# A change to a kernel

A Trainium2 kernel in raw Bass. Each change is traced through the code before it is run; then its result is given, and at the end why.

## The inputs

From the reference program:

~~~python
D_MODEL = 1024
BATCH = 1
SEQ = 256
DEPTH = 2
N_A_LAYERS = DEPTH // 2
N_B_LAYERS = DEPTH - N_A_LAYERS
RET_HEADS = 4
RET_QK_DIM = D_MODEL // RET_HEADS
RET_V_DIM = 2 * RET_QK_DIM
RET_CHUNK = 128
RET_THETA = 10000.0
RET_IN_WIDTH = 2 * RET_HEADS * RET_QK_DIM + 2 * RET_HEADS * RET_V_DIM
DIFF_HEADS = 8
DIFF_HEAD_DIM = D_MODEL // (2 * DIFF_HEADS)
DIFF_V_DIM = 2 * DIFF_HEAD_DIM
ROPE_THETA = 500000.0
ROPE_DIM = DIFF_HEAD_DIM // 4
Q_BLOCK = 128
PEER_HEADS = 8
PEER_N_KEYS = 128
PEER_N_EXPERTS = PEER_N_KEYS * PEER_N_KEYS
PEER_KEY_DIM = 256
PEER_TOPK = 16
PEER_CHUNK = 128
DN_ALPHA = (2 * DEPTH) ** 0.25
DN_BETA = (8 * DEPTH) ** -0.25
LN_EPS = 1e-5
DEPTH_2 = 1
CHUNK = 64
D_A = D_MODEL // 2
N_A = 64
H_A = D_A // N_A
LORA_W = max(32, int(round(1.8 * D_A ** 0.5 / 32)) * 32)
LORA_A = max(32, int(round(1.8 * D_A ** 0.5 / 32)) * 32)
LORA_G = max(32, int(round(0.6 * D_A ** 0.8 / 32)) * 32)
LNX_EPS = 64e-5
D_B = D_MODEL // 2
HD_B = 64
def setup_inputs(seed=0):
    out = dict(first_inputs(seed))
    for name, value in second_inputs(seed + 1).items():
        if name != "x":
            out[name + "_2"] = value
    return out
def setup_inputs(seed=0):
    import zlib
    import numpy as np
    out = dict(_drawn_inputs(seed))
    spreads = {}
    factors = {'diff_subln_g': 6.605,
     'rwkv_w_up_2': 8.0,
     'rwkv_a0_2': 5.395,
     'rwkv_k_k_2': 4.751,
     'rwkv_k_a_2': 3.59,
     'rwkv_lnx_g_2': 4.011,
     'rwkv_lnx_b_2': 8.0,
     'fox_q_norm_2': 7.01,
     'fox_k_norm_2': 7.829,
     'ffn2_norm_2': 3.04}
    for name, (base, spread) in spreads.items():
        noise = np.random.default_rng([zlib.crc32(name.encode()), seed]).standard_normal(out[name].shape)
        drawn = base * np.exp(spread * noise) if base else spread * noise
        out[name] = __import__('jax').numpy.asarray(drawn.astype(out[name].dtype))
    for name, factor in factors.items():
        out[name] = (out[name] * factor).astype(out[name].dtype)
    return out
~~~

## The kernel

This version passes the check below. Parts that the changes do not touch are left out, as marked.

~~~python
import math
from contextlib import ExitStack
import numpy as np
import concourse.bass as bass
from concourse import mybir
F32 = mybir.dt.float32
U32 = mybir.dt.uint32
FR = mybir.dt.float32r
ALU = mybir.AluOpType
ACT = mybir.ActivationFunctionType
AX = mybir.AxisListType.X
T = 256
DM = 1024
UNIT = 1024
NR = 4
NH = 3
ALPHA = 4.0 ** 0.25
LN_EPS = 1e-5
LNX_EPS = 64e-5
RMS_EPS = 1e-6
NEG = -1e30
ACT_ONEHOTS = 3
LAM_INIT = 0.8 - 0.6 * math.exp(-0.3)
COLS = {}
# ... lines 25 to 29 left out
NCOL = _n
CON = {}
_n = 0
for _name, _w in (("ident", 128), ("iota", 128), ("causal", 256), ("dcos", 16), ("dsin", 16), ("mhalf", 8),
                  ("bdones", 128), ("eye2", 64)):
    CON[_name] = _n
    _n += _w
NCON = _n
RT = 512 + 512 + 4 * 384
MK = 64 * 9
class Queue:
    def __init__(self, sem, chain):
        self.sem, self.chain = sem, chain
        self.n = 0
        self.ops = []
        self.free = False
    def put(self, fn, waits, sig=True):
        waits = list(waits)
        if self.chain and self.n and not self.free:
            waits.append((self.sem, self.n))
        if sig:
            self.n += 1
        self.ops.append((waits, fn, self.sem if sig else None))
        return (self.sem, self.n)
    def emit(self, eng):
        seen = {}
        for waits, fn, sem in self.ops:
            for s, v in waits:
                if seen.get(s.name, 0) < v:
                    seen[s.name] = v
                    eng.wait_ge(s, v)
            ins = fn(eng)
            if sem is not None:
                ins.then_inc(sem, 1)
class Elem(Queue):
    def tt(self, out, a, b, op, *w):
        return self.put(lambda e: e.tensor_tensor(out, a, b, op), w)
    def ts(self, out, a, s1, s2, op0, op1, *w):
        if s2 is None:
            return self.put(lambda e: e.tensor_scalar(out, a, s1, None, op0), w)
        return self.put(lambda e: e.tensor_scalar(out, a, s1, s2, op0, op1), w)
    def stt(self, out, a, s, b, op0, op1, *w):
        return self.put(lambda e: e.scalar_tensor_tensor(out=out, in0=a, scalar=s, in1=b, op0=op0, op1=op1), w)
    def copy(self, out, a, *w):
        return self.put(lambda e: e.tensor_copy(out, a), w)
    def set(self, out, v, *w):
        return self.put(lambda e: e.memset(out, v), w)
    def red(self, out, a, op, *w):
        return self.put(lambda e: e.tensor_reduce(out, a, AX, op), w)
    def recip(self, out, a, *w):
        return self.put(lambda e: e.reciprocal(out, a), w)
    def bn(self, out, a, *w):
        return self.put(lambda e: e.bn_stats(out, a), w)
    def bna(self, out, a, *w):
        return self.put(lambda e: e.bn_aggr(out, a), w)
    def max8(self, out, a, *w):
        return self.put(lambda e: e.max(out, a), w)
    def idx8(self, out, m, a, *w):
        return self.put(lambda e: e.max_index(out, m, a), w)
    def rep8(self, out, m, a, *w):
        return self.put(lambda e: e.match_replace(out, m, a, -3e38), w)
    def scan(self, out, a, b, *w):
        return self.put(lambda e: e.tensor_tensor_scan(out, a, b, 0.0, ALU.mult, ALU.add), w)
class Scalar(Queue):
    def act(self, out, a, f, *w, bias=0.0, scale=1.0, acc=None):
        if acc is None:
            return self.put(lambda e: e.activation(out, a, f, bias=bias, scale=scale), w)
        return self.put(lambda e: e.activation(out, a, f, bias=bias, scale=scale, accum_out=acc), w)
    def copy(self, out, a, *w):
        return self.put(lambda e: e.activation(out, a, ACT.Copy), w)
class Tensor(Queue):
    def mark(self):
        return (self.sem, self.n)
    def mm(self, out, l, r, start, stop, *w, sig=False):
        return self.put(lambda e: e.matmul(out, l, r, start=start, stop=stop), w, sig)
    def tr(self, out, a, ident, *w, sig=False):
        return self.put(lambda e: e.transpose(out, a, ident), w, sig)
class Bank:
    def __init__(self, t):
        self.ap = t[:, :]
        self.free = ()
def b3(ap, shape, at):
    return ap.unsqueeze(at).broadcast_to(shape)
def program(nc, A, out, stop=99):
    ctx = ExitStack()
    with ctx:
        def sb(name, n):
            return ctx.enter_context(nc.sbuf_tensor(name, [128, n], F32))
        def sem(name):
            return ctx.enter_context(nc.semaphore(name))
        def both(name, n):
            at = -(-nc.sbuf_base // 32) * 32
            t = sb(name, n)
            return t, nc.alloc_sbuf_tensor_at(name + "_r", [128, n], FR, offset=at)
        def sbr(name, n):
            return ctx.enter_context(nc.sbuf_tensor(name, [128, n], FR))
        W, WF = both("W", 32768)
# ... lines 127 to 134 left out
        small = sb("small", 128)
        selT = sb("selT", 768)
        nselt = sb("nsel", 256)
        nsel = nselt[:, :]
        oht, ohr = both("oht", 2048)
        xT = xTr[:, :].rearrange("p (c t) -> p c t", c=8)
        x = xt[:, :].rearrange("p (a d) -> p a d", a=2)
        banks = [Bank(ctx.enter_context(nc.psum_tensor(f"ps{i}", [128, 512], F32))) for i in range(8)]
        PE = Tensor(sem("s_pe"), False)
        DV = Elem(sem("s_dve"), True)
        PL = Elem(sem("s_pool"), True)
        AC = Scalar(sem("s_act"), True)
        def C(name, w=None):
            o = CON[name]
            return con[:, o:o + (w or {"ident": 128, "iota": 128, "causal": 256, "dcos": 16, "dsin": 16,
                                       "mhalf": 8, "bdones": 128, "eye2": 64}[name])]
        ident = C("ident")
        def pc(name, i=0, rows=slice(0, 128)):
            return col[rows, COLS[name] + i:COLS[name] + i + 1]
        top = [0]
        def alloc(n, at=None):
            if at is not None:
                top[0] = at
            o = top[0]
            top[0] += n
            assert top[0] <= 32768, top[0]
            return W[:, o:o + n]
        def parts(chunks):
            o = top[0]
            alloc(chunks * 512)
            return WF[:, o:o + chunks * 512].rearrange("p (c t) -> p c t", c=chunks)
        nb = [0]
        pool = [list(range(8))]
        def bank():
            b = banks[pool[0][nb[0] % len(pool[0])]]
            nb[0] += 1
            return b
        def weave(parts):
            parts = [[g, list(p), 0] for g, p in parts]
            whole, at = pool[0], nb[0]
            while parts:
                for q in list(parts):
                    pool[0], nb[0] = q[1], q[2]
                    if next(q[0], "end") == "end":
                        parts.remove(q)
                    q[2] = nb[0]
            pool[0], nb[0] = whole, at
# ... lines 182 to 184 left out
        def load(pairs, *w):
            s = load_sems[nl[0]]
            nl[0] += 1
            for i, (o, a) in enumerate(pairs):
                def go(e, o=o, a=a):
                    e.dma_start(o, a).then_inc(s, 16)
                PL.ops.append((list(w) if i == 0 else [], go, None))
            return (s, 16 * len(pairs))
        sem_ring = [sem(f"s_w{i}") for i in range(NR)]
        tiles = []
        released = []
        plan = []
        sub = [DV]
        done = {}
        used = {}
        def as32(ap):
            return ap.bitcast(F32)
        def arrive(i):
            return (sem_ring[i % NR], 16 * (i // NR + 1))
        def split(i):
            if i in done or i >= len(plan) or plan[i][1]:
                return
            n = sum(not raw for _, raw in plan[:i]) % NH
            r, h, l = ring[i % NR][:, :], hi[n][:, :], lo[n][:, :]
            t = AC.copy(h, r, arrive(i), *([used[n]] if n in used else []))
            q = sub[0]
            t = q.tt(l, r, as32(h), ALU.subtract, t)
            released[i] = t
            done[i] = (n, t)
# ... lines 214 to 227 left out
        def to_T(src, nchunk, dst, waits):
            toks = []
            for c in range(0, nchunk, 2):
                b = bank()
                k = 0
                for j in range(2):
                    for tt in range(2):
                        t = PE.tr(b.ap[:, j * 256 + tt * 128:j * 256 + tt * 128 + 128], src(tt, c + j), ident,
                                  *(list(waits) + list(b.free) if k == 0 else []), sig=k == 3)
                        k += 1
# ... lines 238 to 242 left out
        def to_parts(src, nchunk, dst, waits, gain=None):
            for c in range(0, nchunk, 2):
                b = bank()
                k = 0
                for j in range(2):
                    for tt in range(2):
                        t = PE.tr(b.ap[:, j * 256 + tt * 128:j * 256 + tt * 128 + 128], src(tt, c + j), ident,
                                  *(list(waits) + list(b.free) if k == 0 else []), sig=k == 3)
                        k += 1
                pv = b.ap.rearrange("p (j t) -> p j t", j=2)
                if gain is None:
                    e = AC.copy(dst[:, c:c + 2, 0:256], pv, t)
                    e = DV.tt(dst[:, c:c + 2, 256:512], pv, as32(dst[:, c:c + 2, 0:256]), ALU.subtract, e)
                else:
                    for j in range(2):
                        e = AC.act(dst[:, c + j, 0:256], pv[:, j, :], ACT.Identity, t, scale=pc(gain, c + j))
                    for j in range(2):
                        e = DV.stt(dst[:, c + j, 256:512], pv[:, j, :], pc(gain, c + j),
                                   as32(dst[:, c + j, 0:256]), ALU.mult, ALU.subtract, e)
                b.free = (e,)
            return [e]
        def mat_t(src, waits):
            n, (h, l), arr = take(src)
            b = bank()
            for k in range(8):
                PE.mm(b.ap, h[:, k * 128:k * 128 + 128], xT[:, k, :], k == 0, False,
                      *((arr, *waits, *b.free) if k == 0 else ()))
                tok = PE.mm(b.ap[:, 0:256], l[:, k * 128:k * 128 + 128], xT[:, k, 0:256], False, k == 7, sig=k == 7)
            used[n] = tok
            return b, tok
        HS = [oht[:, 0:256], oht[:, 256:512]]
# ... lines 274 to 276 left out
        def halves(out, b, tok, *w):
            u = hn[0] % 2
            hn[0] += 1
            t = AC.copy(hs[u], b.ap[:, 256:512], tok, *hs_used[u])
            t = DV.tt(out, b.ap[:, 0:256], hs[u], ALU.add, t, *w)
            hs_used[u] = (t,)
            b.free = (t,)
            return t
        def mat_n(srcs, waits):
            bs = [bank(), bank()]
            for q, src in enumerate(srcs):
                n, (h, l), arr = take(src)
# ... lines 289 to 301 left out
        def mat_out(srcs, lhs, waits, prep=None):
            bs = [bank() for _ in range(4)]
            n_ = len(srcs)
            pt = prep(0) if prep else None
# ... lines 306 to 330 left out
        def rsqrt(outp, inp, n, scale, eps, *w):
            t = DV.ts(outp, inp, scale, eps, ALU.mult, ALU.add, *w)
            mh = C("mhalf", 1)
            shp = list(outp.shape)
            return PL.tt(outp, outp, mh.broadcast_to(shp) if len(shp) == 2 else b3(mh, shp, 1), ALU.pow, t)
        def layer_norm(bs, tok, gbtok):
            for tt in range(2):
# ... lines 338 to 345 left out
            for tt in range(2):
                DV.ts(x[:, tt, :], x[:, tt, :], rs_mv[:, tt, 0:1], rs_r[:, tt:tt + 1], ALU.subtract, ALU.mult, t)
                DV.tt(x[:, tt, :], x[:, tt, :], gbt[:, 0:1024], ALU.mult, gbtok)
                t = DV.tt(x[:, tt, :], x[:, tt, :], gbt[:, 1024:2048], ALU.add)
            return t
        def rms(xs, xtok):
            for tt in range(2):
                t = AC.act(xs[:, tt, :], x[:, tt, :], ACT.Square, xtok, acc=rs_s[:, tt:tt + 1])
            t = rsqrt(rs_r, rs_s, 2, 1.0 / DM, RMS_EPS, t)
            for tt in range(2):
                t = DV.ts(xs[:, tt, :], x[:, tt, :], rs_r[:, tt:tt + 1], None, ALU.mult, None, t)
            return t
        def gb_load(i, *w):
            return load([(gbt[:, 0:1024], prow(2 * i, 1024)), (gbt[:, 1024:2048], prow(2 * i + 1, 1024))], *w)
        def prow(r, n):
            return A["prow"][r:r + 1, 0:n].broadcast_to([128, n])
        def flow():
# ... lines 363 to 366 left out
            def retention(xtok):
                CS, SC = tabs[:, 0:512], tabs[:, 512:1024]
# ... lines 369 to 378 left out
                ptok = None
                for h in range(4):
                    for z in range(2):
                        for j in range(2):
                            b, t = mat_t(A["ret_qk"][(h * 2 + z) * 2 + j], xtok)
                            halves(xq[z][:, j * 256:j * 256 + 256], b, t)
                        DV.tt(m1, xq[z], CS, ALU.mult, ldr)
                        DV.tt(m2, xq[z], SC, ALU.mult)
                        DV.tt(qk[z][:, 0:256], m1[:, 0:256], m1[:, 256:512], ALU.subtract)
                        qt = DV.tt(qk[z][:, 256:512], m2[:, 0:256], m2[:, 256:512], ALU.add)
                    bs, t = mat_n([A["ret_vg"][h * 8 + j] for j in range(4)], xtok)
                    for tt in range(2):
                        vt = AC.copy(v[tt], bs[tt].ap, t)
                        bs[tt].free = (vt,)
                    b = bank()
                    q, k = qk
                    for c in range(2):
                        PE.mm(b.ap[:, 0:256], k[:, c * 256:c * 256 + 128], q[:, c * 256:c * 256 + 256], c == 0, c == 1,
                              *((qt, *b.free) if c == 0 else ()))
                    for c in range(2):
                        t = PE.mm(b.ap[:, 256:384], k[:, c * 256 + 128:c * 256 + 256], q[:, c * 256 + 128:c * 256 + 256],
                                  c == 0, c == 1, sig=c == 1)
                    st_t = DV.tt(sT, b.ap[:, 0:384], masks[:, h, :], ALU.mult, t)
                    b.free = (st_t,)
                    bs, t = mat_n([A["ret_vg"][h * 8 + 4 + j] for j in range(4)], xtok)
                    for tt in range(2):
                        gt = AC.act(sg[tt], bs[tt].ap, ACT.Silu, t, *([ptok] if ptok else []))
                        bs[tt].free = (gt,)
                    ys = [bank(), bank()]
                    PE.mm(ys[0].ap, sT[:, 0:128], v[0], True, True, st_t, vt, *ys[0].free)
                    PE.mm(ys[1].ap, sT[:, 128:256], v[0], True, False, *ys[1].free)
                    t = PE.mm(ys[1].ap, sT[:, 256:384], v[1], False, True, sig=True)
                    for tt in range(2):
                        DV.bn(st[:, tt * 6:tt * 6 + 6], ys[tt].ap, t)
                        DV.bna(mv[:, tt * 2:tt * 2 + 2], st[:, tt * 6:tt * 6 + 6])
                    mvv = mv.rearrange("p (a s) -> p a s", a=2)
                    r = rsqrt(rr, mvv[:, :, 1], 2, 1.0, LN_EPS)
                    for tt in range(2):
                        d = DV.ts(yn[tt], ys[tt].ap, mv[:, tt * 2:tt * 2 + 1], rr[:, tt:tt + 1], ALU.subtract, ALU.mult, r)
                        ys[tt].free = (d,)
                        ptok = DV.tt(yn[tt], yn[tt], sg[tt], ALU.mult, gt)
                    if h == 3:
                        gbtok = gb_load(0, gt)
                    yt = to_parts(lambda tt, c: yn[tt][:, c * 128:c * 128 + 128], 4, ygT[:, h * 4:h * 4 + 4, :], [ptok])
                bs, t = mat_out([A["ret_out"][i] for i in range(16)], lambda k: ygT[:, k, :], yt)
                return layer_norm(bs, t, gbtok)
            xn = retention(xtok)
            def peer_flow(l, xn, gbi):
                xtok = to_parts(lambda tt, c: x[:, tt, c * 128:c * 128 + 128], 8, xT, [xn])
                Wv = W[:, :].rearrange("p (a t) -> p a t", t=256)
                A0 = 64
                qT = alloc(4096, A0 * 256).rearrange("p (c t) -> p c t", c=16)
                sc = [alloc(2048) for _ in range(2)]
                scw = alloc(2048)
                cand = alloc(2048)
                cw = alloc(256)
                s16 = alloc(256)
                i16f = alloc(256)
                topv, ev = alloc(128), alloc(128)
                jf = [alloc(128) for _ in range(2)]
                ssum, rinv = alloc(8), alloc(8)
                picks = [[alloc(128) for _ in range(3)] for _ in range(2)]
                i16u, posu, ju = alloc(256).bitcast(U32), alloc(128).bitcast(U32), alloc(128).bitcast(U32)
                for i in range(16):
                    b, t = mat_t(A["peer_q"][l * 16 + i], xtok)
                    qt = halves(qT[:, i, :], b, t)
                kt = [take(A["peer_k"][l * 2 + j], True) for j in range(2)]
                for tt in range(2):
                    for g in range(4):
                        b = bank()
                        for j in range(4):
                            hp = g * 4 + j
                            at = (hp % 8) * 128
                            t = PE.mm(b.ap[:, j * 128:j * 128 + 128], qT[:, hp, tt * 128:tt * 128 + 128],
                                      kt[hp // 8][1][:, at:at + 128], True, True,
                                      *((qt, kt[hp // 8][2], *b.free) if j == 0 else ()), sig=j == 3)
                        e = AC.copy(sc[tt][:, g * 512:g * 512 + 512], b.ap, t)
                        b.free = (e,)
                for i, _, _ in kt:
                    released[i] = t
                sctok = e
                ut = [oht[:, 512:768], oht[:, 768:1024]]
                utt = [(), ()]
                late = []
                def u_unit(i):
                    b, t = mat_t(A["peer_u"][l * 128 + i], xtok)
                    t = halves(ut[i % 2], b, t, *utt[i % 2])
                    e = gelu()
                    late.append((i, t))
                    return e
                def gelu():
                    e = None
                    if late:
                        i, t = late.pop()
                        e = AC.act(Wv[:, i, :], ut[i % 2], ACT.Gelu_apprx_tanh, t)
                        utt[i % 2] = (e,)
                    return e
                res = {}
                def topk():
                    for tt in range(2):
                        s = sc[tt].rearrange("p (c n) -> p c n", c=16)
                        sw = scw.rearrange("p (c n) -> p c n", c=16)
                        for c in range(16):
                            o = c * 16
                            DV.max8(s16[:, o:o + 8], s[:, c, :], sctok)
                            DV.idx8(i16u[:, o:o + 8], s16[:, o:o + 8], s[:, c, :])
                            DV.rep8(sw[:, c, :], s16[:, o:o + 8], s[:, c, :])
                            yield
                            DV.max8(s16[:, o + 8:o + 16], sw[:, c, :])
                            DV.idx8(i16u[:, o + 8:o + 16], s16[:, o + 8:o + 16], sw[:, c, :])
                            yield
                        DV.copy(i16f, i16u)
                        yield
                        sv = s16.rearrange("p (h z n) -> p h z n", h=8, z=2)
                        iv = i16f.rearrange("p (h z n) -> p h z n", h=8, z=2)
                        c4 = cand.rearrange("p (h i j) -> p h i j", h=8, i=16)
                        for h in range(8):
                            DV.tt(c4[:, h], b3(sv[:, h, 0, :], [128, 16, 16], 2), b3(sv[:, h, 1, :], [128, 16, 16], 1), ALU.add)
                            if h % 2:
                                yield
                        for h in range(8):
                            ch = cand[:, h * 256:h * 256 + 256]
                            o = h * 16
                            DV.max8(topv[:, o:o + 8], ch)
                            DV.idx8(posu[:, o:o + 8], topv[:, o:o + 8], ch)
                            DV.rep8(cw, topv[:, o:o + 8], ch)
                            yield
                            DV.max8(topv[:, o + 8:o + 16], cw)
                            DV.idx8(posu[:, o + 8:o + 16], topv[:, o + 8:o + 16], cw)
                            yield
                        tv = topv.rearrange("p (h k) -> p h k", h=8)
                        e3 = ev.rearrange("p (h k) -> p h k", h=8)
                        t = DV.tt(e3, tv, tv[:, :, 0:1].broadcast_to([128, 8, 16]), ALU.subtract)
                        t = AC.act(ev, ev, ACT.Exp, t)
                        yield
                        DV.red(ssum, e3, ALU.add, t)
                        DV.recip(rinv, ssum)
                        DV.tt(picks[tt][2].rearrange("p (h k) -> p h k", h=8), e3, b3(rinv, [128, 8, 16], 2), ALU.mult)
                        for z in range(2):
                            if z == 0:
                                DV.ts(ju, posu, 4, None, ALU.logical_shift_right, None)
                            else:
                                DV.ts(ju, posu, 15, None, ALU.bitwise_and, None)
                            DV.copy(jf[z], ju)
                            yield
                            eq = cand.rearrange("p (k j) -> p k j", j=16)
                            DV.tt(eq, b3(jf[z], [128, 128, 16], 2), b3(C("iota")[:, 0:16], [128, 128, 16], 1), ALU.is_equal)
                            yield
                            for h in range(8):
                                eh = eq[:, h * 16:h * 16 + 16, :]
                                DV.tt(eh, eh, b3(iv[:, h, z, :], [128, 16, 16], 1), ALU.mult)
                                if h % 2:
                                    yield
                            res["topk"] = DV.red(picks[tt][z], eq, ALU.add)
                            yield
                steps = topk()
                for i in range(64):
                    for _ in range(3):
                        next(steps, None)
                    u_unit(i)
                assert next(steps, "end") == "end"
                sv3 = selT[:, :].rearrange("p (z t) -> p z t", z=3)
                for tt in range(2):
                    b = bank()
                    for z in range(3):
                        t = PE.tr(b.ap[:, z * 128:z * 128 + 128], picks[tt][z], ident,
                                  *((res["topk"], *b.free) if z == 0 else ()), sig=z == 2)
                    DV.copy(sv3[:, :, tt * 128:tt * 128 + 128],
                            b.ap[:, 0:384].rearrange("p (z t) -> p z t", z=3), t)
                    selt = DV.ts(nsel[:, tt * 128:tt * 128 + 128], b.ap[:, 0:128], -1.0, None, ALU.mult, None)
                    b.free = (selt,)
                for i in range(64, 128):
                    u_unit(i)
                e = gelu()
                oh = [z[:, q * 1024:q * 1024 + 1024].rearrange("p (s z n) -> p s z n", s=4, z=2)
                      for z in (oht[:, :], xTt[:, :]) for q in range(2)]
                iota = C("iota")
                DV.free = True
                oused = [(e, PE.mark())] * 4
                prods = {}
                for g in range(64 + 2):
                    if g < 64:
                        p = g % 4
                        for s in range(4):
                            tk = g * 4 + s
                            tb = DV.ts(oh[p][:, s, 1, :], iota, sv3[:, 1, tk:tk + 1], sv3[:, 2, tk:tk + 1],
                                       ALU.is_equal, ALU.mult, selt, *oused[p])
                            if s < ACT_ONEHOTS:
                                ta = AC.act(oh[p][:, s, 0, :], iota, ACT.Abs, selt, *oused[p], bias=nsel[:, tk:tk + 1])
                                ta = AC.act(oh[p][:, s, 0, :], oh[p][:, s, 0, :], ACT.Relu, bias=1.0, scale=-1.0)
                            else:
                                tb = DV.ts(oh[p][:, s, 0, :], iota, sv3[:, 0, tk:tk + 1], None, ALU.is_equal, None)
                        b = bank()
                        for s in range(4):
                            t = PE.mm(b.ap[:, s * 128:s * 128 + 128], oh[p][:, s, 1, :], oh[p][:, s, 0, :], True, True,
                                      *((ta, tb, *b.free) if s == 0 else ()), sig=s == 3)
                        oused[p] = (t,)
                        prods[g] = (b, t)
                    if g >= 2:
                        b, t = prods[g - 2]
                        wg = Wv[:, :, (g - 2) * 4:(g - 2) * 4 + 4]
                        gt = DV.tt(wg, wg, b.ap.rearrange("p (s a) -> p a s", s=4), ALU.mult, t, e)
                        b.free = (gt,)
                gbtok = gb_load(gbi, prods[63][1])
                ohp = ohr[:, :].rearrange("p (s t) -> p s t", s=4)
                prep_used.clear()
                AC.free = True
                def prep(k):
                    v = ohp[:, k % 4, :]
                    t = AC.copy(v[:, 0:256], Wv[:, k, :], gt, *([prep_used[k % 4]] if k >= 4 else [prods[63][1]]))
                    return DV.tt(v[:, 256:512], Wv[:, k, :], as32(v[:, 0:256]), ALU.subtract, t)
                bs, t = mat_out([A["peer_v"][l * 128 + i] for i in range(128)], lambda k: ohp[:, k % 4, :], [gt], prep)
                DV.free = False
                AC.free = False
                return layer_norm(bs, t, gbtok)
            if stop > 1:
                xn = peer_flow(0, xn, 1)
            def softmax(b, kw, mask, s, p, mx, ss, t, *w):
                bv = b.ap.rearrange("p (m k) -> p m k", m=2)[:, :, 0:kw]
                d = DV.tt(s[:, :, 0:kw], bv, b3(mask, [128, 2, kw], 1), ALU.add, t, *w)
                b.free = (d,)
                DV.red(mx, s[:, :, 0:kw], ALU.max)
                d = DV.ts(mx, mx, -0.125, None, ALU.mult, None)
                for m in range(2):
                    a = AC.act(p[:, m, 0:kw], s[:, m, 0:kw], ACT.Exp, d, bias=mx[:, m:m + 1], scale=0.125,
                               acc=ss[:, m:m + 1])
                return a
            def diff(xn, gbi):
                lamt = alloc(256, 0)
                lp = alloc(128)
                ls = alloc(8)
                sub = alloc(128)
                lt = load([(lamt, prow(12, 256)), (sub, prow(11, 128))], xn)
                xtok = to_parts(lambda tt, c: x[:, tt, c * 128:c * 128 + 128], 8, xT, [xn])
                lv = lamt.rearrange("p (a b n) -> p a b n", a=2, b=2)
                DV.tt(lp.rearrange("p (a n) -> p a n", a=2), lv[:, :, 0, :], lv[:, :, 1, :], ALU.mult, lt)
                d = DV.red(ls[:, 0:2], lp.rearrange("p (a n) -> p a n", a=2), ALU.add)
                a = AC.act(ls[:, 2:4], ls[:, 0:2], ACT.Exp, d)
                DV.tt(ls[:, 4:5], ls[:, 3:4], ls[:, 2:3], ALU.subtract, a)
                nlam_t = DV.ts(ls[:, 5:6], ls[:, 4:5], -LAM_INIT, None, ALU.add, None)
                nlam = ls[:, 5:6]
                nat = [alloc(2048).rearrange("p (a d) -> p a d", a=2) for _ in range(3)]
# ... lines 621 to 650 left out
                def heads(tt, h0, ob):
# ... lines 652 to 657 left out
                    for h in range(h0, h0 + 4):
                        b = bank()
                        t = PE.mm(b.ap[:, 0:kw], qT[0:64, h, tt * 128:tt * 128 + 128], kT[0:64, h, 0:kw], True, True,
                                  *qkt, *b.free, sig=True)
# ... lines 662 to 667 left out
                        DV.tt(ss[:, 3:4], ss[:, 3:4], nlam, ALU.mult)
                        DV.ts(at[:, 0:kw], p[:, 0, 0:kw], ss[:, 2:3], None, ALU.mult, None, *trt)
                        d = DV.stt(at[:, 0:kw], p[:, 1, 0:kw], ss[:, 3:4], at[:, 0:kw], ALU.mult, ALU.add)
                        b = bank()
                        for kb in range(tt + 1):
                            t = PE.tr(b.ap[:, kb * 128:kb * 128 + 128], at[:, kb * 128:kb * 128 + 128], ident,
                                      *((d, *b.free) if kb == 0 else ()), sig=kb == tt)
                        trt = (t,)
# ... lines 676 to 689 left out
                for tt in range(2):
                    ov = o[:, tt, :].rearrange("p (h d) -> p h d", h=8)
                    DV.tt(sq[:, tt, :], o[:, tt, :], o[:, tt, :], ALU.mult, oc)
                    DV.red(rr[:, tt, :], sq[:, tt, :].rearrange("p (h d) -> p h d", h=8), ALU.add)
                    t = rsqrt(rr[:, tt, :], rr[:, tt, :], 8, 1.0 / 128, LN_EPS)
                    DV.tt(ov, ov, b3(rr[:, tt, :], [128, 8, 128], 2), ALU.mult, t)
                    t = DV.stt(ov, ov, 1.0 - LAM_INIT, b3(sub, [128, 8, 128], 1), ALU.mult, ALU.mult)
                oT = parts(8)
                tk = to_parts(lambda tt, c: o[:, tt, c * 128:c * 128 + 128], 8, oT, [t])
# ... lines 699 to 711 left out
                def cut(i, d):
                    a = AC.copy(hid[:, i, 0:256], t2[i % 2], d)
                    return DV.tt(hid[:, i, 256:512], t2[i % 2], as32(hid[:, i, 0:256]), ALU.subtract, a)
# ... lines 715 to 735 left out
            def mixer(xn):
# ... lines 737 to 739 left out
                BD = [alloc(2048, 0 if i == 0 else None).rearrange("p (u n) -> p u n", u=16) for i in range(5)]
                bon, gT, eL = alloc(1024), alloc(1024), alloc(1024)
                base = top[0]
                P = alloc(14 * 256).rearrange("p (c t) -> p c t", c=14)
                U = [alloc(514).rearrange("p (c t) -> p c t", c=2) for _ in range(2)]
# ... lines 745 to 749 left out
                FOX = 32768 - 3072
                assert top[0] <= FOX
                fnat.append(alloc(1024, FOX).rearrange("p (a d) -> p a d", a=2))
                fqT = alloc(1024).rearrange("p (c t) -> p c t", c=4)
                fkT = alloc(1024).rearrange("p (c t) -> p c t", c=4)
                mkp = eL[:, 0:MK]
                hs[:] = [tmp[:, 512:768], tmp[:, 768:1024]]
                nrm, wf = selT[:, 0:128], selT[:, 128:192]
                fz = [oht[0:8, 1536:1792], oht[0:8, 1792:2048], selT[0:8, 192:448], selT[0:8, 448:704]]
                c4 = lambda z: z.rearrange("p (c t) -> p c t", c=4)
                ldu = load([(upt[0:64, :], A["wup"]), (gpt[0:96, :], A["gup"])])
                fl = load([(nrm[:, 0:64], prow(9, 64)), (nrm[:, 64:128], prow(10, 64)), (wf, A["in_f"])])
                for i in range(5):
                    zt = PL.set(BD[i], 0.0, *xtok)
                for i in range(2):
                    zu = DV.set(U[i][:, :, 0:1], 0.0, *xtok)
                zr = DV.set(rst, 1.0)
                zr = DV.set(rst.rearrange("p (u t) -> p u t", u=16)[:, :, 0:1], 0.0)
                ut = [None, None]
                res = {}
                g4 = lambda z, g: z[:, g * 512:g * 512 + 512]
                un = lambda z, i: z[:, i * 128:i * 128 + 128]
                def rwkv():
# ... lines 773 to 786 left out
                    for c in range(0, 4, 2):
                        b = bank()
                        for j in range(2):
                            t = PE.mm(b.ap[:, j * 256:j * 256 + 256], upt[0:32, (c + j) * 128:(c + j) * 128 + 128],
# ... lines 791 to 793 left out
                        b.free = (e,)
                        b = bank()
                        for j in range(2):
                            t = PE.mm(b.ap[:, j * 256:j * 256 + 256], upt[32:64, (c + j) * 128:(c + j) * 128 + 128],
# ... lines 798 to 800 left out
                        b.free = (e,)
                        b = bank()
                        for j in range(2):
                            t = PE.mm(b.ap[:, j * 256:j * 256 + 256], gpt[0:96, (c + j) * 128:(c + j) * 128 + 128],
                                      P[0:96, 13, :], True, True, *(b.free if j == 0 else ()), sig=j == 1)
                        e = AC.copy(c4(gT)[:, c:c + 2, :], b.ap.rearrange("p (j t) -> p j t", j=2), t)
                        b.free = (e,)
                    DV.ts(lgd, lgd, -math.exp(-0.5), None, ALU.mult, None, e)
                    DV.scan(Lc, rst, lgd)
                    d = DV.tt(eP, Lc, lgd, ALU.subtract)
# ... lines 811 to 814 left out
                    for c in range(4):
                        DV.ts(c4(kk)[:, c, :], k_[:, c, :], pc("kk", c), None, ALU.mult, None)
                    d = DV.tt(tmp, kk, kk, ALU.mult)
                    yield
                    for c in range(0, 4, 2):
                        b = bank()
                        for j in range(2):
                            t = PE.mm(b.ap[:, j * 256:j * 256 + 256], C("bdones"), c4(tmp)[:, c + j, :], True, True,
                                      *((d, *b.free) if j == 0 else ()), sig=j == 1)
                        d2 = DV.ts(c4(kn)[:, c:c + 2, :], b.ap.rearrange("p (j t) -> p j t", j=2), 1e-24, None, ALU.max, None, t)
                        b.free = (d2,)
                    a = AC.act(kn, kn, ACT.Sqrt, d2)
# ... lines 827 to 829 left out
                    for c in range(4):
                        DV.ts(c4(kk)[:, c, :], c4(av)[:, c, :], 1.0, pc("ka", c), ALU.subtract, ALU.mult)
                        DV.stt(c4(kk)[:, c, :], c4(kk)[:, c, :], 1.0, k_[:, c, :], ALU.add, ALU.mult)
                    for c in range(4):
                        d = DV.stt(c4(tmp)[:, c, :], r_[:, c, :], pc("rk", c), c4(kk)[:, c, :], ALU.mult, ALU.mult)
                    for c in range(0, 4, 2):
                        b = bank()
                        for j in range(2):
                            t = PE.mm(b.ap[:, j * 256:j * 256 + 256], C("bdones"), c4(tmp)[:, c + j, :], True, True,
# ... lines 839 to 856 left out
                    LT = alloc(2048, base)
                    MT, BT, KT = alloc(2048), alloc(2048), alloc(2048)
                    X, XT = alloc(2048), alloc(2048)
                    CT, T1 = alloc(1024), alloc(1024)
                    Vs = alloc(1024)
                    res["o"] = alloc(1024)
                    assert top[0] <= FOX
                    h2 = lambda z, g: z[:, (g % 2) * 512:(g % 2) * 512 + 512]
                    uh = lambda z, i: z[:, (i % 8) * 128:(i % 8) * 128 + 128]
# ... lines 866 to 870 left out
                    def prod(lhs, rhs, g, *w):
                        b = bank()
                        for j in range(4):
                            t = PE.mm(b.ap[:, j * 128:j * 128 + 128], lhs(g * 4 + j), rhs(g * 4 + j), True, True,
                                      *((*w, *b.free) if j == 0 else ()), sig=j == 3)
                        return b, t
                    for g in range(4):
# ... lines 878 to 883 left out
                        DV.tt(v8(g4(X, g)), v8(b.ap), mm8(2), ALU.mult, t)
                        x0 = DV.tt(v4(g4(X, g)), v4(g4(X, g)), mm4(ident), ALU.add)
                        b.free = (x0,)
                        DV.tt(v8(g4(XT, g)), v8(g4(LT, g)), mm8(3), ALU.mult)
                        x0 = DV.tt(v4(g4(XT, g)), v4(g4(XT, g)), mm4(ident), ALU.add)
                    for lev in range(5):
                        for gp in (0, 2):
# ... lines 891 to 908 left out
                    for g in range(2):
                        b = bank()
                        for j in range(8):
                            i = g * 8 + j
# ... lines 913 to 917 left out
                    for bdm in (bBD, kBD):
                        for g in range(4):
                            b = bank()
                            for j in range(4):
                                t = PE.tr(b.ap[:, j * 128:j * 128 + 128], bdm[:, g * 4 + j, :], ident,
                                          *(b.free if j == 0 else ()), sig=j == 3)
                            nt = AC.copy(bdm[:, g * 4:g * 4 + 4, :].rearrange("p u n -> p (u n)"), b.ap, t)
# ... lines 925 to 927 left out
                    S = sc_[:, 0:256].rearrange("p (c v) -> p c v", c=4)
                    R = sc_[:, 256:512].rearrange("p (c v) -> p c v", c=4)
                    SA = sc_[:, 512:768].rearrange("p (c v) -> p c v", c=4)
                    Y = sc_[:, 1024:2048]
# ... lines 932 to 934 left out
                    for n in range(4):
                        b = bank()
                        for c in range(4):
                            i = c * 4 + n
# ... lines 939 to 944 left out
                        b.free = (rt,)
                        b = bank()
                        for c in range(4):
                            t = PE.mm(b.ap[:, c * 64:c * 64 + 64], un(XT, c * 4 + n), R[:, c, :], True, True,
# ... lines 949 to 952 left out
                        if n < 3:
                            b = bank()
                            for c in range(4):
                                i = c * 4 + n
                                o = b.ap[:, c * 64:c * 64 + 64]
                                PE.mm(o, bBD[:, i, :], SA[:, c, :], True, False, *((sat, *b.free) if c == 0 else ()))
                                t = PE.mm(o, kBD[:, i, :], Vu(i), False, True, sig=c == 3)
                            by = bank()
                        for_y = bank() if n == 3 else by
                        for c in range(4):
                            i = c * 4 + n
# ... lines 964 to 971 left out
                        if n < 3:
# ... lines 973 to 977 left out
                            for c in range(4):
                                st_tok = DV.ts(S[:, c, :], S[:, c, :], pC[:, c * 4 + n:c * 4 + n + 1], None,
                                               ALU.mult, None)
                            b.free = (st_tok,)
# ... lines 982 to 984 left out
                    sq = sc_[:, 0:1024].rearrange("p (u v) -> p u v", u=16)
                    DV.red(mu, y3, ALU.add, yt)
                    DV.ts(mu, mu, 1.0 / 64, None, ALU.mult, None)
                    DV.tt(y3, y3, b3(mu, [128, 16, 64], 2), ALU.subtract)
                    DV.tt(sq, y3, y3, ALU.mult)
                    DV.red(va, sq, ALU.add)
                    t = rsqrt(va, va, 16, 1.0 / 64, LNX_EPS)
                    for h in range(2):
# ... lines 993 to 995 left out
                    for g in range(2):
                        b = bank()
                        for j in range(8):
                            t = PE.mm(b.ap[:, j * 64:j * 64 + 64], aBD[:, g * 8 + j, :], C("eye2"), True, True,
                                      *((yd, *b.free) if j == 0 else ()), sig=j == 7)
                        for j in range(2):
                            c = g * 2 + j
                            d = DV.ts(yT[:, c * 256:c * 256 + 256], b.ap[:, j * 256:j * 256 + 256], pc("lg", c), pc("lb", c),
                                      ALU.mult, ALU.add, t)
                        b.free = (d,)
                    DV.tt(yT, yT, bon, ALU.add)
                    res["y"] = (yT, DV.tt(yT, yT, gT, ALU.mult), yt)
                def fox():
                    sqf = oht[:, 0:512].rearrange("p (h d) -> p h d", h=8)
                    rr = sm[:, 96:104]
                    for z in range(3):
                        bs, t = mat_n([A["in_fox"][z * 4 + j] for j in range(4)], xtok)
                        yield
                        for tt in range(2):
                            e = AC.copy(fnat[z][:, tt, :], bs[tt].ap, t)
                            bs[tt].free = (e,)
                            if z < 2:
                                nv = fnat[z][:, tt, :].rearrange("p (h d) -> p h d", h=8)
                                DV.tt(sqf, nv, nv, ALU.mult, e)
                                DV.red(rr, sqf, ALU.add)
                                t2 = rsqrt(rr, rr, 8, 1.0 / 64, RMS_EPS)
                                DV.tt(nv, nv, b3(rr, [128, 8, 64], 2), ALU.mult, t2)
                                yield
                                nd = DV.tt(nv, nv, b3(nrm[:, z * 64:z * 64 + 64], [128, 8, 64], 1), ALU.mult, fl)
                    b = bank()
                    for k in range(16):
                        t = PE.mm(b.ap[0:8, 0:256], wf[:, k // 2 * 8:k // 2 * 8 + 8],
                                  as32(xT[:, k // 2, k % 2 * 256:k % 2 * 256 + 256]), k == 0, k == 15,
                                  *((fl, *b.free) if k == 0 else ()), sig=k == 15)
                    d = DV.ts(fz[0], b.ap[0:8, 0:256], pc("fb", 0, slice(0, 8)), None, ALU.add, None, t)
                    b.free = (d,)
                    yield
                    a = AC.act(fz[1], fz[0], ACT.Abs, d)
                    a = AC.act(fz[1], fz[1], ACT.Exp, scale=-1.0)
                    a = AC.act(fz[1], fz[1], ACT.Ln, bias=1.0)
                    DV.ts(fz[0], fz[0], 0.0, None, ALU.min, None, a)
                    DV.tt(fz[0], fz[0], fz[1], ALU.subtract, a)
                    DV.set(fz[2], 1.0)
                    DV.scan(fz[3], fz[2], fz[0])
                    DV.ts(fz[0], fz[3], 8.0, None, ALU.mult, None)
                    fd = DV.ts(fz[1], fz[3], -8.0, None, ALU.mult, None)
                    c8, nc8 = fz[0], fz[1]
                    tq = to_T(lambda tt, c: fnat[0][:, tt, c * 128:c * 128 + 128], 4, fqT, [nd, fd])
# ... lines 1044 to 1051 left out
                    pt = strd = ()
                    while "o" not in res:
                        yield
                    o = res["o"].rearrange("p (a d) -> p a d", a=2)
                    ob = banks[7]
                    for tt in range(2):
                        kw = 128 * (tt + 1)
                        mask = C("causal")[:, 256 - kw:256]
                        for hp in range(4):
                            b = bank()
                            t = (*qkt, *b.free)
                            for m_ in range(2):
                                h = hp * 2 + m_
                                ov = b.ap[:, m_ * 256:m_ * 256 + kw]
                                q = slice(m_ * 64, m_ * 64 + 64)
                                row = ident[0:8, h:h + 1]
                                PE.mm(ov, fqT[q, hp, tt * 128:tt * 128 + 128], fkT[q, hp, 0:kw], True, False, *t)
                                PE.mm(ov, row.broadcast_to([8, 128]), nc8[:, 0:kw], False, False, fd)
# ... lines 1070 to 1075 left out
                            d = DV.tt(s[:, :, 0:kw], p[:, :, 0:kw], b3(ss[:, 2:4], [128, 2, kw], 2), ALU.mult)
                            b = bank()
                            for m_ in range(2):
                                for kb in range(tt + 1):
                                    t = PE.tr(b.ap[:, m_ * 256 + kb * 128:m_ * 256 + kb * 128 + 128],
                                              s[:, m_, kb * 128:kb * 128 + 128], ident,
                                              *((d, *b.free) if m_ + kb == 0 else ()), sig=m_ == 1 and kb == tt)
                            strd = (t,)
# ... lines 1084 to 1096 left out
                        yield
                    res["oc"] = (o, oc)
                weave([(rwkv(), [0, 1, 2, 3]), (fox(), [4, 5, 6])])
                yT, d, yt = res["y"]
                o, oc = res["oc"]
                top[0] = base + 1024
                m = alloc(2048).rearrange("p (a d) -> p a d", a=2)
                gate = alloc(2048).rearrange("p (a d) -> p a d", a=2)
                def gates(name, *w):
                    for nbk in range(2):
                        bs, t = mat_n([A[name][nbk * 4 + j] for j in range(4)], [yt, *xtok])
                        for tt in range(2):
                            e = AC.act(gate[:, tt, nbk * 512:nbk * 512 + 512], bs[tt].ap, ACT.Sigmoid, t, *w)
                            bs[tt].free = (e,)
                    return e
# ... lines 1112 to 1124 left out
                oT = parts(4)
                assert top[0] <= base + 8192 + 4096
                tk = to_parts(lambda tt, c: o[:, tt, c * 128:c * 128 + 128], 4, oT, [oc])
                ge = gates("in_gb", md)
# ... lines 1129 to 1163 left out
        plan[:] = tiles
        for q in (PE, DV, PL, AC):
            q.n, q.ops = 0, []
        for b in banks:
# ... lines 1168 to 1178 left out
        def _(eng):
            seen = {}
            for i, (src, _) in enumerate(tiles):
                if i >= NR:
                    s, v = released[i - NR]
                    if seen.get(s.name, 0) < v:
                        seen[s.name] = v
                        eng.wait_ge(s, v)
                eng.dma_start(ring[i % NR][:, :], src).then_inc(sem_ring[i % NR], 16)
            eng.wait_ge(xn[0], xn[1])
            eng.dma_start(out.rearrange("(a p) d -> p a d", p=128), x).then_inc(s_out, 16)
            eng.wait_ge(s_out, 16)
        @block.gpsimd
        def _(eng):
            seen = {}
            for waits, fn, sm_ in PL.ops:
                for s, v in waits:
                    if seen.get(s.name, 0) < v:
                        seen[s.name] = v
                        eng.wait_ge(s, v)
                ins = fn(eng)
                if sm_ is not None:
                    ins.then_inc(sm_, 1)
        @block.scalar
        def _(eng):
            AC.emit(eng)
        @block.vector
        def _(eng):
            DV.emit(eng)
        @block.tensor
        def _(eng):
            PE.emit(eng)
def tiles_t(w):
    n = w.shape[1]
    return w.reshape(8, 128, n // 128, 128).transpose(2, 1, 0, 3).reshape(n // 128, 128, UNIT)
def tiles_n(w):
    n = w.shape[1]
    return w.reshape(4, 2, 128, n // 512, 512).transpose(3, 0, 2, 1, 4).reshape(n // 128, 128, UNIT)
def tiles_o(w):
    return w.reshape(w.shape[0] // 128, 128, UNIT)
def constants():
    f = np.float32
    con = np.zeros((128, NCON), f)
    def put(name, a):
        con[:, CON[name]:CON[name] + a.shape[1]] = a
    p = np.arange(128)
    put("ident", np.eye(128, dtype=f))
    put("iota", np.tile(np.arange(128, dtype=f), (128, 1)))
    put("causal", np.concatenate([np.zeros((128, 128), f), np.where(p[None, :] <= p[:, None], 0, NEG).astype(f)], 1))
# ... lines 1228 to 1257 left out
    def lev(row, c, b):
        return same & (row // (2 * b) == c // (2 * b)) & ((row // b) % 2 == 1) & ((c // b) % 2 == 0)
# ... lines 1260 to 1289 left out
    def pc(name, a):
        a = a.reshape(-1, 128).T
        pcol[:, COLS[name]:COLS[name] + a.shape[1]] = a
# ... lines 1293 to 1312 left out
    def w13(a, b):
        c = np.stack([a.reshape(1024, 22, 128), b.reshape(1024, 22, 128)], 2).reshape(1024, 5632)
        return tiles_t(c)
# ... lines 1316 to 1334 left out
def kernel(stop=99, **inputs):
    import concourse.bacc as _bacc
    from concourse.bass_utils import run_bass_kernel_spmd as _run
    arrays = {k: np.ascontiguousarray(a) for k, a in layout({k: np.asarray(a) for k, a in inputs.items()}).items()}
    nc = _bacc.Bacc("TRN2", target_bir_lowering=False, num_devices=1)
    aps = {k: nc.dram_tensor(f"in_{k}", a.shape, mybir.dt.from_np(a.dtype), kind="ExternalInput").ap()
           for k, a in arrays.items()}
    out = nc.dram_tensor("out_0", (T, DM), F32, kind="ExternalOutput").ap()
    program(nc, aps, out, stop)
    r = _run(nc, [{f"in_{k}": a for k, a in arrays.items()}], core_ids=[0])
    return r.results[0]["out_0"].reshape(1, T, DM)
~~~

## The check

Each version is built for the chip and then run in the instruction-level simulator with its race detector on. The run must end, and the outputs must be finite and agree with the reference within bounds. A version can fail by a data race, a semaphore race, a deadlock, NaN or inf, wrong values, a read of memory that it has not written, or a refusal by the build. The simulator fills memory that was never written with NaN and refuses most reads of bytes that still belong to an earlier tile. The race detector takes semaphore waits and drains, with what follows from them, as order. Queue order serves between TensorE's matmuls and transposes, except in the row-tile case below; on another engine it does not order a compute instruction's write after an earlier compute instruction's read, whatever the distance. It also counts as data races, when nothing orders them, two engines on one PSUM bank and 32-partition quadrant, reads included; two matmuls from different row tiles of one tiling mode into one bank and quadrant; and two Pool instructions in which different Q7 cores both read or both write the same 16 partitions, the cores being counted from each operand's start partition. A wait on an engine's compute instruction covers its earlier compute instructions. Most reads of SBUF or PSUM bytes last written under another tensor's name are refused, padding included.

## Change 1, to the kernel above

~~~diff
--- before.py
+++ after.py
@@ -426,7 +426,7 @@
             def peer_flow(l, xn, gbi):
                 xtok = to_parts(lambda tt, c: x[:, tt, c * 128:c * 128 + 128], 8, xT, [xn])
                 Wv = W[:, :].rearrange("p (a t) -> p a t", t=256)
-                A0 = 64
+                A0 = 69
                 qT = alloc(4096, A0 * 256).rearrange("p (c t) -> p c t", c=16)
                 sc = [alloc(2048) for _ in range(2)]
                 scw = alloc(2048)
@@ -529,30 +529,30 @@
                                 DV.tt(eh, eh, b3(iv[:, h, z, :], [128, 16, 16], 1), ALU.mult)
                                 if h % 2:
                                     yield
-                            res["topk"] = DV.red(picks[tt][z], eq, ALU.add)
+                            d = DV.red(picks[tt][z], eq, ALU.add)
                             yield
+                        b = bank()
+                        for z in range(3):
+                            t = PE.tr(b.ap[:, z * 128:z * 128 + 128], picks[tt][z], ident,
+                                      *((d, *b.free) if z == 0 else ()), sig=z == 2)
+                        DV.copy(sv3[:, :, tt * 128:tt * 128 + 128],
+                                b.ap[:, 0:384].rearrange("p (z t) -> p z t", z=3), t)
+                        res["sel"] = DV.ts(nsel[:, tt * 128:tt * 128 + 128], b.ap[:, 0:128], -1.0, None, ALU.mult, None)
+                        b.free = (res["sel"],)
+                sv3 = selT[:, :].rearrange("p (z t) -> p z t", z=3)
+                sub[0] = PL
                 steps = topk()
-                for i in range(64):
-                    for _ in range(3):
-                        next(steps, None)
-                    u_unit(i)
-                assert next(steps, "end") == "end"
-                sv3 = selT[:, :].rearrange("p (z t) -> p z t", z=3)
-                for tt in range(2):
-                    b = bank()
-                    for z in range(3):
-                        t = PE.tr(b.ap[:, z * 128:z * 128 + 128], picks[tt][z], ident,
-                                  *((res["topk"], *b.free) if z == 0 else ()), sig=z == 2)
-                    DV.copy(sv3[:, :, tt * 128:tt * 128 + 128],
-                            b.ap[:, 0:384].rearrange("p (z t) -> p z t", z=3), t)
-                    selt = DV.ts(nsel[:, tt * 128:tt * 128 + 128], b.ap[:, 0:128], -1.0, None, ALU.mult, None)
-                    b.free = (selt,)
-                for i in range(64, 128):
+                for i in range(128):
+                    for _ in range(1 + i % 2):
+                        end = next(steps, "end")
+                    assert i < A0 + 24 or end == "end"
                     u_unit(i)
                 e = gelu()
+                sub[0] = DV
                 oh = [z[:, q * 1024:q * 1024 + 1024].rearrange("p (s z n) -> p s z n", s=4, z=2)
                       for z in (oht[:, :], xTt[:, :]) for q in range(2)]
                 iota = C("iota")
+                selt = res["sel"]
                 DV.free = True
                 oused = [(e, PE.mark())] * 4
                 prods = {}
~~~

### Trace

1. The hunks.
- Hunk 1: `A0` goes from 64 to 69, so every scratch buffer of `peer_flow` (`qT`, `sc`, `scw`, `cand`, `cw`, `s16`, `i16f`, `topv`, `ev`, `jf`, `ssum`, `rinv`, `picks`, `i16u`, `posu`, `ju`) moves up 5 rows of `Wv` (256 floats a row).
- Hunk 2a: the three transposes of `picks[tt]`, the copy to `sv3` and the write of `nsel` move into `topk()`, with one `bank()` call per `tt`. `res["sel"]` replaces `selt`.
- Hunk 2b: `sub[0] = PL` moves the `tt` in `split` to GpSimd for the loop; `sub[0] = DV` restores it.
- Hunk 2c: one loop of 128 trips with `1 + i % 2` steps of `topk` per trip, and a new assert.
- Hunk 2d: `selt = res["sel"]`.

2. Does the scratch fit in `W`? The sizes add to 4096 + 4096 + 2048 + 2048 + 768 + 256 + 256 + 16 + 768 + 512 = 14864. The start is 69 × 256 = 17664, the end 32528, and `assert top[0] <= 32768` holds with 240 floats (960 bytes) spare.

3. Placement in floats and in rows of `Wv`:
- `qT` 17664–21759, rows 69–84
- `sc[0]` rows 85–92, `sc[1]` rows 93–100
- `scw` rows 101–108, `cand` rows 109–116
- `cw` 117, `s16` 118, `i16f` 119, `topv`/`ev` 120, `jf` 121
- `ssum`, `rinv` 31232–31247, `picks` 31248–32015 (rows 122–125), `i16u`, `posu`, `ju` 32016–32527 (rows 125–127)

4. Yields per `tt`: 32 for the 16 chunks, 1 after `DV.copy(i16f, i16u)`, 4, 16, 1 after the Exp, and 2 × (1 + 1 + 4 + 1) = 14. That is 68 per `tt` and 136 in all, so call 137 returns "end". The old loop made 192 calls, which agrees with its assert.

5. Calls made through trip i: 3(i+1)/2 for odd i, 3i/2 + 1 for even i. Trip 0 gives 1, trip 1 gives 3, trip 45 gives 69, trip 89 gives 135, trip 90 gives 136, trip 91 gives 138. Call 69 (trip 45) emits the transposes for tt = 0, and call 137 (trip 91) those for tt = 1. The assert needs "end" from i = 93, and an exhausted generator returns "end". It holds through trip 127. `sv3` is bound before `topk()` first runs.

6. Do Gelu writes land on live scratch? `u_unit(i)` calls `gelu()`, which writes `Wv[:, i-1, :]`.
- Rows 69–84 (`qT`) were last read by the score matmuls. The Gelu waits on `halves`, which waits on a later `mat_t` token, and that covers earlier TensorE work.
- Rows 85–92 (`sc[0]`) are written in trips 86–93. The last read of `sc[0]` is in call 31 (trip 20), on the chained DV queue, before the `halves` op that the Gelu waits for.
- Row 93 (`sc[1]`) is written in trip 94 and waits on `halves(93)`, emitted after `topk` ends in trip 91.
- Rows 122–125 (`picks`) are read by transposes emitted in trips 45 and 91, before `mat_t(122)` on PE, whose token covers them.
All of these close through `t` in `AC.act(Wv[:, i, :], ut[i % 2], ACT.Gelu_apprx_tanh, t)`.

7. The moved transposes. `d` is the reduce for z = 1; `picks[tt][0]` and `picks[tt][2]` were written earlier on the chained DV queue, so `d` covers them. Every bank taken in the loop has `free` set before the next `bank()`: `halves` ends with `b.free = (t,)`, and the new block ends with `b.free = (res["sel"],)`. The copy waits on `t`, the `ts` follows by chain, and only DV reads this bank. `res["sel"]` ends as the tt = 1 token, later than the tt = 0 one. Earlier readers of `selT` from layer 0 are covered through `xn` and the DV chain.

8. Deadlock in the new order? Apart from `arrive(i)`, which names a ring DMA that sync issues after waiting on `released[i - NR]`, every wait names a token emitted earlier in the trace. The transposes in trip 45 wait on DV work already emitted; the Exp on AC waits on an earlier DV op. PL also carries `load` DMAs and `rsqrt`, but none is emitted inside the loop. No cycle appears in the printed lines.

9. The operands on GpSimd: `q.tt(l, r, as32(h), ALU.subtract, t)`. `r`, `h` and `l` are SBUF views `[:, :]`, so the ban on PSUM does not apply. The Trainium skill, GPSIMD Engine Reference, gives core k partitions 16k to 16k+15; with operands starting at partition 0 each core keeps its own partitions, and PL is chained (`Elem(sem("s_pool"), True)`). `l` is probably float32r like `h`, whose declaration is left out; whether Pool may write that dtype, the Trainium skill does not say.

10. Order of the Pool write of `lo[n]` against its earlier readers. The matmuls reading `l` set `used[n]`. `AC.copy(h, r, arrive(i), used[n])` waits on it and on the DMA arrival, and the Pool op waits on that copy's token `t`. The read of `r` and the write of `l` are both covered transitively.

11. The earlier writer of `lo[n]` at the engine switch. At the first Pool split, `lo[n]` was written by DV, read by PE after that split's token, and `used[n]` follows. The chain DV write, PE read, AC copy, Pool write holds, and in reverse after `sub[0] = DV`.

12. Ring release. `released[i] = t` now holds a `s_pool` token for these tiles, and the sync loop does `s, v = released[i - NR]` with `seen` keyed by `s.name`, so it waits on either semaphore. The gpsimd block increments `sm_` by 1 for each signalling op. `done[i] = (n, t)` carries the same token; `take`, which passes it on as `arr`, is left out, as are `mat_out` and `mat_n`.

13. Removed waits. The old block's waits on `res["topk"]` and `b.free` reappear as `d` and `b.free`. The one-hot stage still waits on `selt`, `e` and `PE.mark()`. `halves` waits on AC and so on PE; it never relied on the DV-side split by chain, because PE waits on `arr`.

14. Values. The same subtraction of `h` from `r` runs in fp32 on either engine, and the top-k arithmetic is unchanged. Rows 64–68 are now free of scratch and still written by Gelu in trips 65–69.

15. Weighing. Space, yield count, row overlap, bank rotation and ring release all close on printed lines. The riskiest new access to memory is the Gelu write of row 93 onto `sc[1]`, closed by its wait on `halves(93)`, which is chained after the end of `topk` in trip 91. The open point is the dtype of the Pool write of `l`, which would be a refusal by the build, and no printed line shows one. The forecast is a pass.

Verdict before the run: it passes the check (chance of passing: 77 in 100).

### Result

The version passed the check.

## Why change 1 passed

A near version read memory that it had not written, or went out of bounds:

~~~text
RuntimeError: Attempt to read data for sbuf tensor nsel (id: 25) accessed memory that's uninitialized
~~~

From that version to this one:

~~~diff
--- before.py
+++ after.py
@@ -532,12 +532,12 @@
                             d = DV.red(picks[tt][z], eq, ALU.add)
                             yield
-                    b = bank()
-                    for z in range(3):
-                        t = PE.tr(b.ap[:, z * 128:z * 128 + 128], picks[tt][z], ident,
-                                  *((d, *b.free) if z == 0 else ()), sig=z == 2)
-                    DV.copy(sv3[:, :, tt * 128:tt * 128 + 128],
-                            b.ap[:, 0:384].rearrange("p (z t) -> p z t", z=3), t)
-                    res["sel"] = DV.ts(nsel[:, tt * 128:tt * 128 + 128], b.ap[:, 0:128], -1.0, None, ALU.mult, None)
-                    b.free = (res["sel"],)
+                        b = bank()
+                        for z in range(3):
+                            t = PE.tr(b.ap[:, z * 128:z * 128 + 128], picks[tt][z], ident,
+                                      *((d, *b.free) if z == 0 else ()), sig=z == 2)
+                        DV.copy(sv3[:, :, tt * 128:tt * 128 + 128],
+                                b.ap[:, 0:384].rearrange("p (z t) -> p z t", z=3), t)
+                        res["sel"] = DV.ts(nsel[:, tt * 128:tt * 128 + 128], b.ap[:, 0:128], -1.0, None, ALU.mult, None)
+                        b.free = (res["sel"],)
                 sv3 = selT[:, :].rearrange("p (z t) -> p z t", z=3)
                 sub[0] = PL
~~~

The most fragile place is the block moved into `topk()`. It writes one half of the token columns per run: `nsel[:, tt * 128:tt * 128 + 128]` and `sv3[:, :, tt * 128:tt * 128 + 128]`. The one-hot loop reads every token column of `sv3`, and of `nsel` those with `s < ACT_ONEHOTS`, with `tk = g * 4 + s` running from 0 to 255. The rule comes from the code and the check: each column read must be written first, so the block must run for both values of `tt`.

Its indentation inside `for tt in range(2):` ensures that. With 68 yields per `tt`, it is emitted at call 69 (trip 45) and call 137 (trip 91). `selt = res["sel"]` is then the later token on the chained DV queue and covers both halves.

In the near version the block stood one level out, after the loop, and ran once with `tt` = 1. Columns 0 to 127 of `nsel` were never written. The message names `nsel` as uninitialized; the read is likely `bias=nsel[:, tk:tk + 1]` at `tk` = 0. The same columns of `sv3` also lacked this writer, though the message does not name them.

The Gelu writes onto scratch rows are ordered by `t` from `halves`. Behaviour on the chip: not run.

The trace in hindsight. Step 6 recounts correctly: the last read of `sc[0]` is in call 31 (trip 20), since in call 32 (trip 21) the second `DV.idx8` of chunk 15 reads `sw[:, c, :]`. Its conclusion stands, because row 85 is not written before trip 86. Steps 4, 5 and 7 decided it: 68 yields per `tt`, the block emitted at calls 69 and 137, and `res["sel"]` as the later token. The scratch total 14864, its end 32528 and the rows of step 3 recount correctly. Step 9 guessed the dtype of `l`; steps 8, 10, 11 and 12 rested on `take` and `mat_out`, which are left out in whole or part. The result settles those doubts for the build and the simulator: the GpSimd write of `l` was accepted and no race or deadlock was reported.

To carry over. When a block that writes a slice indexed by `tt` is moved into a generator, check from its indentation that it still runs for every `tt`, and count the `next` calls to confirm that the last run is emitted before the readers and before its scratch rows are overwritten.
